# A change to a kernel

A Trainium2 kernel in Tile for eight cores. Each change is traced through the code before it is run; then its result is given, and at the end why.

## The inputs

From the reference program:

~~~python
D_MODEL = 1024
BATCH = 1
SEQ = 256
DEPTH = 1
DEC_BATCH = 1
DEC_SEQ = 2048
PAST_LEN = 128
EPS = 1e-6
POOL_WINDOWS = (2, 4, 8, 16)
POOL_GROUPS = len(POOL_WINDOWS)
POOL_WIDTH = D_MODEL
POOL_GDIM = POOL_WIDTH // POOL_GROUPS
FOUR_GROUPS = 4
FOUR_WIDTH = D_MODEL // 2
FOUR_GDIM = FOUR_WIDTH // FOUR_GROUPS
ATTN_HEADS = 4
ATTN_WIDTH = D_MODEL // 2
HEAD_DIM = ATTN_WIDTH // ATTN_HEADS
N_MEM = 256
N_BRANCH = 3
IN_SPLITS = (POOL_WIDTH, POOL_WIDTH, FOUR_WIDTH, FOUR_WIDTH, ATTN_WIDTH, ATTN_WIDTH, N_BRANCH * D_MODEL)
IN_WIDTH = sum(IN_SPLITS)
kernel_name = "gated_pool_fourier_memxattn_encoder"
_drawn_inputs = setup_float32
def setup_float32(seed: int = 0) -> dict:
    key = jax.random.key(0)
    ks = jax.random.split(key, 20)
    f32 = jnp.float32
    nrm = lambda k, shp, s: jax.random.normal(k, shp, f32) * s
    return {
        'x_prompt': nrm(ks[0], (BATCH, SEQ, D_MODEL), 1.0),
        'x_sample': nrm(ks[1], (DEC_BATCH, DEC_SEQ, D_MODEL), 1.0),
        'mem_prompt': nrm(ks[2], (BATCH, N_MEM, D_MODEL), 1.0),
        'mem_sample': nrm(ks[3], (DEC_BATCH, N_MEM, D_MODEL), 1.0),
        'norm_in': 1.0 + nrm(ks[4], (DEPTH, D_MODEL), 0.05),
        'norm_mem': 1.0 + nrm(ks[5], (DEPTH, D_MODEL), 0.05),
        'w_in': nrm(ks[6], (DEPTH, D_MODEL, IN_WIDTH), D_MODEL ** -0.5),
        'w_pool_grp': nrm(ks[7], (DEPTH, POOL_GROUPS, POOL_GDIM, POOL_GDIM), POOL_GDIM ** -0.5),
        'pool_scale': 1.0 + nrm(ks[8], (DEPTH, POOL_WIDTH), 0.05),
        'w_four_grp': nrm(ks[9], (DEPTH, FOUR_GROUPS, FOUR_GDIM, FOUR_GDIM), FOUR_GDIM ** -0.5),
        'w_kv': nrm(ks[10], (DEPTH, D_MODEL, 2 * ATTN_WIDTH), D_MODEL ** -0.5),
        'w_pool_out': nrm(ks[11], (DEPTH, POOL_WIDTH, D_MODEL), POOL_WIDTH ** -0.5),
        'w_four_out': nrm(ks[12], (DEPTH, FOUR_WIDTH, D_MODEL), FOUR_WIDTH ** -0.5),
        'w_attn_out': nrm(ks[13], (DEPTH, ATTN_WIDTH, D_MODEL), ATTN_WIDTH ** -0.5),
        'b_gate': nrm(ks[14], (DEPTH, N_BRANCH * D_MODEL), 0.1),
        'w_o': nrm(ks[15], (DEPTH, D_MODEL, D_MODEL), D_MODEL ** -0.5),
        'norm_f': 1.0 + nrm(ks[16], (D_MODEL,), 0.05),
    }
def setup_float32(seed=0):
    import zlib
    import numpy as np
    out = dict(_drawn_inputs(seed))
    spreads = {}
    factors = {'norm_mem': 8.0, 'pool_scale': 4.466, 'b_gate': 4.364}
    for name, (base, spread) in spreads.items():
        noise = np.random.default_rng([zlib.crc32(name.encode()), seed]).standard_normal(out[name].shape)
        drawn = base * np.exp(spread * noise) if base else spread * noise
        out[name] = __import__('jax').numpy.asarray(drawn.astype(out[name].dtype))
    for name, factor in factors.items():
        out[name] = (out[name] * factor).astype(out[name].dtype)
    return out
def setup_inputs():
    return {k: jnp.asarray(v).astype(jnp.bfloat16) for k, v in setup_float32(0).items()}
~~~

## The kernel

This version passes the check below.

~~~python
from contextlib import ExitStack
import numpy as np
import ml_dtypes
import concourse.bass as bass
from concourse import mybir
from concourse.expressions import smax, smin
from concourse.libnrt import PhysicalAddress, logical_to_physical_core_id
from concourse.replica_groups import get_dma_mask_from_physical
BF = mybir.dt.bfloat16
F32 = mybir.dt.float32
ALU = mybir.AluOpType
ACT = mybir.ActivationFunctionType
AX = mybir.AxisListType
GROUPS = [list(range(8))]
NP_BF = ml_dtypes.bfloat16
EPS = 1e-6
WIN = (2, 4, 8, 16)
CA, CP, CB = 0, 128, 160
NT = 288
def input_shard_spec():
    s = ("core_a", "core_b", "hbm")
    return {"mem_prompt": (None, s, None), "mem_sample": (None, s, None)}
def _bases(r):
    return 64 * r, 1024 + 64 * r, 960 - 64 * r, 1984 - 64 * r
HALO = {(0, 0): 0, (1, 0): 9, (2, 1): 18, (3, 1): 26, (0, 1): 34, (1, 1): 42, (2, 0): 50, (3, 0): 58}
def _selection_tables():
    out = np.zeros((8, 116, 116), np.float32)
    for r in range(8):
        for s, b in enumerate(_bases(r)):
            for h, (first, load) in enumerate(((b - 8, max(b - 8, 0)), (b + 64, min(b + 64, 2040)))):
                for c in range(8):
                    if 0 <= first + c < 2048:
                        out[r, HALO[s, h] + first + c - load, 16 * s + 8 * h + c] = 1
        base = min(max(32 * r - 8, 0), 208)
        for c in range(48):
            t = 32 * r - 8 + c
            if 0 <= t < 256:
                out[r, 66 + t - base, 64 + c] = 1
        n0, n1 = (8 if r else 0), 17
        if r:
            terms = ((n0, (1, 1, 1, 1)), (HALO[3, 1], (1, 1, -1, -1)), (HALO[2, 1], (1, -1, -1, 1)), (n1, (1, -1, 1, -1)))
        else:
            terms = ((n0, (1, 1, 0, 0)), (n1, (1, -1, 0, 0)), (114, (0, 0, 1, 1)), (115, (0, 0, 1, -1)))
        for row, signs in terms:
            out[r, row, 112:116] = signs
    return out.astype(NP_BF)
def _pair_table():
    p = np.arange(128)
    return np.concatenate([(p[:, None] % n == p[None, :] % n).astype(np.float32) for n in (64, 32)], axis=1)
def _dft_tables():
    S = 2048
    sc = 0.5 / np.sqrt(S * 128.0)
    n = (64 * np.arange(8)[:, None, None] + 16 * np.arange(4)[None, None, :] + np.arange(16)[None, :, None]).reshape(128, 4)
    out = np.zeros((8, 128, 4, 260), np.float32)
    alt = np.zeros((8, 128, 66), np.float32)
    for r in range(8):
        f = np.array([64 * r, 960 - 64 * r])
        ev = (f[:, None] + 2 * np.arange(33)).reshape(-1)
        od = (f[:, None] + 2 * np.arange(32) + 1).reshape(-1)
        o = 0
        for fn in (np.cos, np.sin):
            for k in (ev, od):
                out[r, :, :, o:o + len(k)] = fn(2 * np.pi * ((n[..., None] * k) % S) / S) * sc
                o += len(k)
        out[r, 0, 0, 196:260] = np.where(od % 4 == 1, sc, -sc)
        alt[r, 0] = np.where(ev % 4 == 0, sc, -sc)
    SP = 256
    scp = 0.5 / np.sqrt(SP * 128.0)
    tp = np.zeros((8, 128, 2, 64), np.float32)
    R, q = np.meshgrid(np.arange(8), np.arange(16), indexing="ij")
    for r in range(8):
        s = 32 * r + np.arange(32)
        for i in range(2):
            tok = (32 * R + 16 * i + q).reshape(-1)
            ang = 2 * np.pi * ((tok[:, None] * s[None, :]) % SP) / SP
            tp[r, :, i, :32] = np.cos(ang) * scp
            tp[r, :, i, 32:] = np.sin(ang) * scp
    return out.astype(NP_BF), alt.astype(NP_BF), tp.astype(NP_BF)
def _channel_table():
    k = np.arange(128)
    ang = 2 * np.pi * ((k[:, None] * k[None, :]) % 128) / 128
    return np.concatenate([np.cos(ang), np.sin(ang)], axis=1).astype(NP_BF)
def _edge_table():
    out = np.zeros((8, 4, 32), np.float32)
    for r in range(8):
        t = np.concatenate([64 * r + np.arange(8), 2040 - 64 * r + np.arange(8), 32 * r + np.arange(8), 32 * r + 24 + np.arange(8)])
        S = np.repeat([2048, 256], 16)
        for g, w in enumerate(WIN):
            out[r, g] = w / (np.minimum(t + w // 2, S) - np.maximum(t - w // 2, 0))
    return out
def kernel(tc, ins, outs):
    nc = tc.nc
    PEe, DV, AC, PO, SY = nc.tensor, nc.vector, nc.scalar, nc.gpsimd, nc.sync
    ORDERED = {mybir.EngineType.PE, mybir.EngineType.Activation, mybir.EngineType.DVE}
    selt = nc.inline_tensor(_selection_tables(), name="c_sel")
    dft, alt, dftp = _dft_tables()
    dftt = nc.inline_tensor(dft, name="c_dft")
    altt = nc.inline_tensor(alt, name="c_alt")
    dftpt = nc.inline_tensor(dftp, name="c_dftp")
    chant = nc.inline_tensor(_channel_table(), name="c_chan")
    edget = nc.inline_tensor(_edge_table(), name="c_edge")
    identt = nc.inline_tensor(np.eye(128, dtype=np.float32).astype(NP_BF), name="c_ident")
    pairt = nc.inline_tensor(_pair_table(), name="c_pair")
    xs_in, xp_in = ins["x_sample"], ins["x_prompt"]
    w_in = ins["w_in"]
    with ExitStack() as es:
        cst = es.enter_context(tc.sbuf_pool(name="cst", bufs=1))
        wr = es.enter_context(tc.sbuf_pool(name="wr", bufs=8))
        act = es.enter_context(tc.sbuf_pool(name="act", bufs=1))
        tmp = es.enter_context(tc.sbuf_pool(name="tmp", bufs=3))
        early_stack = ExitStack()
        ear = early_stack.enter_context(tc.sbuf_pool(name="early", bufs=1))
        psp = es.enter_context(tc.psum_pool(name="ps", bufs=8))
        def ps(dt=F32):
            return psp.tile([128, 512 if dt == F32 else 1024], dt, tag="ps", name="ps")
        def wslot():
            return wr.tile([128, 8, 512], BF, tag="w", name="w")
        def wtile(src, nk=8, after=None):
            t = wslot()
            v = t[:] if nk == 8 else t[:].rearrange("p k n -> p (k n)").rearrange("p (k n) -> p k n", k=nk)
            return behind(SY.dma_start(out=v, in_=src.rearrange("(k p) n -> p k n", p=128)), after, v)
        def behind(d, after, v=None):
            if after is not None:
                tc.add_manual_dep(d.ins, after.ins.name, mybir.DependencyInfo(mybir.DependencyClass.Sync, mybir.DependencyReason.DATA),
                                  reason="load behind the exchange")
            return v
        def win(c, after=None):
            return wtile(w_in[0, :, c * 512:(c + 1) * 512], after=after)
        xA = ear.tile([128, 1024], BF, name="xA")
        xB = ear.tile([128, 1024], BF, name="xB")
        xH = ear.tile([116, 1024], BF, name="xH")
        xP = ear.tile([128, 256], BF, name="xP")
        mem = ear.tile([128, 1024], BF, name="mem")
        sel = ear.tile([116, 116], BF, name="sel")
        ident = cst.tile([128, 128], BF, name="ident")
        vrow = ear.tile([128, 128], BF, name="vrow")
        epst = cst.tile([128, 1], F32, name="epst")
        warm = ear.tile([128, 128], BF, name="warm")
        sq0 = cst.tile([128, 1], F32, name="sq0")
        DV.memset(epst[:], EPS)
        DV.memset(warm[:], 0.0)
        DV.memset(vrow[:], 0.0)
        DV.memset(mem[64:128, :], 0.0)
        eps4 = cst.tile([128, 1], F32, name="eps4")
        DV.memset(eps4[:], 4 * EPS)
        mhalf = cst.tile([128, 1], F32, name="mhalf")
        DV.memset(mhalf[:], -0.5)
        w_pg0 = wslot()
        v_pg0 = w_in[0, :, 1024:1536].rearrange("(k p) n -> p k n", p=128)
        pid = SY.partition_id()
        AC.dma_start(out=w_pg0[:, 0:2, :], in_=v_pg0[:, 0:2, :])
        AC.dma_start(out=vrow[0:8, :], in_=ins["norm_in"][0, :].rearrange("(k p) -> k p", p=128))
        AC.activation(sq0[:], epst[:], ACT.Sqrt)
        xv = xs_in[0].rearrange("(s n) c -> s n c", s=2)
        SY.dma_start(out=xA[:], in_=xv[:, bass.ds(pid * 64, 64), :])
        SY.dma_start(out=xB[:], in_=xv[:, bass.ds(960 - pid * 64, 64), :])
        SY.dma_start(out=xP[:], in_=xp_in[0, bass.ds(pid * 32, 32), :].rearrange("r (h c) -> h r c", h=4))
        PO.dma_start(out=ident[:], in_=identt[:, :])
        pr = ear.tile([128, 128], F32, name="pr")
        PO.dma_start(out=pr[:], in_=pairt[:, 128:256])
        for k in (2, 5):
            SY.dma_start(out=w_pg0[:, k:k + 3, :], in_=v_pg0[:, k:k + 3, :])
        w_pg1 = wslot()
        w_pg = [w_pg0, w_pg1]
        for k in (0, 4):
            SY.dma_start(out=w_pg1[:, k:k + 4, :], in_=w_in[0, :, 1536:2048].rearrange("(k p) n -> p k n", p=128)[:, k:k + 4, :])
        for a, n, b in ((0, 9, smax(pid * 64 - 8, 0)), (9, 9, 1016 + pid * 64), (18, 8, 1024 - pid * 64), (26, 8, smin(2048 - pid * 64, 2040))):
            SY.dma_start(out=xH[a:a + n, :], in_=xs_in[0, bass.ds(b, n), :])
        PO.dma_start(out=xH[114:116, :], in_=xv[:, 512:513, :])
        ppid = PO.partition_id()
        for a, b in ((34, ppid * 64 + 64), (50, 952 - ppid * 64)):
            PO.dma_start(out=xH[a:a + 16, :], in_=xv[:, bass.ds(b, 8), :])
        PO.dma_start(out=xH[66:114, :], in_=xp_in[0, bass.ds(smin(smax(ppid * 32 - 8, 0), 208), 48), :])
        for nm, a, b in (("norm_mem", 8, 16), ("pool_scale", 16, 24), ("b_gate", 24, 48)):
            PO.dma_start(out=vrow[a:b, :], in_=ins[nm][0, :].rearrange("(k p) -> k p", p=128))
        w_q = win(6)
        SY.dma_start(out=sel[:], in_=selt[bass.ds(pid, 1), :, :].rearrange("o p c -> (o p) c"))
        SY.dma_start(out=mem[0:32, :], in_=ins["mem_prompt"][0, :, :])
        SY.dma_start(out=mem[32:64, :], in_=ins["mem_sample"][0, :, :])
        edge = ear.tile([128, 4, 32], F32, name="edge")
        SY.dma_start(out=edge[:], in_=edget[bass.ds(pid, 1), :, :].rearrange("o g t -> (o g t)").partition_broadcast(128))
        w_ag = win(7)
        w_fv = win(4)
        w_k = wtile(ins["w_kv"][0, :, 0:512])
        w_v = wtile(ins["w_kv"][0, :, 512:1024])
        w_pv = [win(0), win(1)]
        w_fg = win(5)
        w_mg = [win(8)]
        wg = ear.tile([128, 4, 2, 256], BF, name="wg")
        SY.dma_start(out=wg[:], in_=ins["w_pool_grp"][0].rearrange("g (i p) d -> p g i d", p=128))
        wfg = ear.tile([128, 4, 128], BF, name="wfg")
        SY.dma_start(out=wfg[:], in_=ins["w_four_grp"][0].rearrange("g p d -> p g d"))
        chan = ear.tile([128, 256], BF, name="chan")
        DT = ear.tile([128, 4, 260], BF, name="DT")
        AT = ear.tile([128, 66], BF, name="AT")
        TP = ear.tile([128, 2, 64], BF, name="TP")
        startup = tc.manual_schedule(engines=ORDERED)
        startup.__enter__()
        tA = [ps(), ps()]
        tR = [ps(), ps(), None]
        first = [ps(), ps(), ps(), ps()]
        def warm_up(n):
            for i in range(n):
                PEe.matmul(first[3][:], lhsT=warm[:], rhs=warm[:].unsqueeze(1).to_broadcast([128, 4, 128]), start=True, stop=True)
        warm_up(9)
        def square_sums(src, T, nm, n=512, between=None):
            qa, r = (ear.tile([T, 1], F32, name=f"q{i}{nm}") for i in range(2))
            ja = tmp.tile([128, 1024], BF, tag="ja", name="ja", bufs=3)
            if n:
                AC.activation(ja[0:T, 0:n], src[:, 0:n], ACT.Square, scale=1.0 / 32, accum_out=qa[:])
            if n == 1024:
                return qa, None, r
            qb = ear.tile([T, 1], F32, name=f"q2{nm}")
            DV.scalar_tensor_tensor(ja[0:T, n:1024], src[:, n:1024], 1.0 / 1024, src[:, n:1024], op0=ALU.mult, op1=ALU.mult,
                                    accum_out=qb[:])
            if between:
                between()
            DV.tensor_scalar(qb[:], qb[:], EPS, None, op0=ALU.add)
            return qa, qb, r
        def root(q, T):
            AC.activation(q[2][:], q[0][:], ACT.Sqrt, bias=(epst[0:T, :] if q[1] is None else q[1][:]))
        def pool_root(q, T, nm):
            r = ear.tile([T, 1], F32, name="rp" + nm)
            PO.tensor_scalar(q[0][:], q[0][:], EPS, None, op0=ALU.add)
            PO.tensor_tensor(r[:], q[0][:], mhalf[0:T, :], op=ALU.pow)
            return r
        def scale_rows(src, q):
            DV.reciprocal(q[2][:], q[2][:])
            DV.tensor_scalar(src[:], src[:], q[2][:], None, op0=ALU.mult)
        vec = cst.tile([128, 8], F32, name="vec")
        xt = act.tile([128, 8, NT], BF, name="xt")
        xh = ear.tile([128, 8, 116], BF, name="xh")
        xs = ear.tile([128, 8, 368], BF, name="xs")
        def transposes(src, d, n):
            ts = []
            for h in range(2):
                t = ps()
                for kk in range(4):
                    k = 4 * h + kk
                    PEe.matmul(t[:, kk * n:(kk + 1) * n], lhsT=src[:, k * 128:(k + 1) * 128], rhs=d, start=True, stop=True)
                ts.append(t[:, 0:4 * n].rearrange("p (k c) -> p k c", k=4))
            return ts
        R0, RN = CP, NT - CP
        def diag(r, nm):
            d = ear.tile([128, 128], BF, name="d" + nm)
            DV.tensor_scalar(d[:], ident[:], r[:], None, op0=ALU.mult)
            return d
        def evac(k, t, c0, n, act):
            if act:
                AC.activation(xt[:, k, c0:c0 + n], t, ACT.Copy, scale=vec[:, k:k + 1])
            else:
                DV.tensor_scalar(xt[:, k, c0:c0 + n], t, vec[:, k:k + 1], None, op0=ALU.mult)
        def first_tiles(ks, c0, n):
            for k in ks:
                for m, t in enumerate(first):
                    PEe.matmul(t[:, c0:c0 + n], lhsT=w_pg[0][:, k, m * 128:(m + 1) * 128], rhs=xt[:, k, c0:c0 + n], start=k == 0, stop=k == 7)
        def rest(k):
            bank, o = (k % 2, k // 2) if k < 6 else (2, k - 6)
            return tR[bank][:, o * RN:(o + 1) * RN]
        def transpose_rest(ks):
            for k in ks:
                if k == 6:
                    tR[2] = ps()
                t = rest(k)
                PEe.matmul(t[:, 32:RN], lhsT=xB[:, k * 128:(k + 1) * 128], rhs=dB[:], start=True, stop=True)
                PEe.matmul(t[:, 0:32], lhsT=xP[:, (k % 2) * 128:(k % 2 + 1) * 128], rhs=dP[:, (k // 2) * 32:(k // 2 + 1) * 32], start=True, stop=True)
        PEe.matmul(tR[0][:, 488:496], lhsT=vrow[0:8, :], rhs=ident[0:8, 0:8], start=True, stop=True)
        qA = square_sums(xA, 128, "A", n=608, between=lambda: DV.tensor_copy(vec[:], tR[0][:, 488:496]))
        root(qA, 128)
        DV.reciprocal(qA[2][:], qA[2][:])
        dA = diag(qA[2], "A")
        warm_up(4)
        def early(k):
            return tR[1 - k][:, 0:128] if k < 2 else tA[k % 2][:, (k // 2) * 128:(k // 2 + 1) * 128]
        def evac_a(k, act):
            evac(k, early(k), 0, 128, act)
        for k in (0, 1, 2, 4, 6, 3, 5, 7):
            PEe.matmul(early(k), lhsT=xA[:, k * 128:(k + 1) * 128], rhs=dA[:], start=True, stop=True)
        qB = square_sums(xB, 128, "B", n=704, between=lambda: evac_a(0, False))
        evac_a(1, True)
        qP = ear.tile([128, 1], F32, name="qP")
        jP = tmp.tile([128, 1024], BF, tag="ja", name="ja", bufs=3)
        AC.activation(jP[:, 0:256], xP[:], ACT.Square, scale=1.0 / 32, accum_out=qP[:])
        first_tiles((0, 1), 0, 128)
        sP = tR[0]
        PEe.matmul(sP[:, 480:481], lhsT=pr[:], rhs=qP[:], start=True, stop=True)
        rP = ear.tile([128, 1], F32, name="rP")
        for k in (2, 3, 4, 6):
            evac_a(k, k % 2 == 1)
        root(qB, 128)
        AC.activation(rP[:], sP[:, 480:481], ACT.Sqrt, bias=epst[:])
        DV.reciprocal(qB[2][:], qB[2][:])
        DV.reciprocal(rP[:], rP[:])
        dB = diag(qB[2], "B")
        dP = diag(rP, "P")
        evac_a(5, True)
        evac_a(7, True)
        first_tiles((2, 3, 4, 6, 5), 0, 128)
        transpose_rest(range(6))
        transpose_rest(range(6, 8))
        first_tiles((7,), 0, 128)
        for k in range(8):
            evac(k, rest(k), R0, RN, k in (1, 3, 5))
        first_tiles(range(8), R0, RN)
        AC.activation(sq0[:], epst[:], ACT.Tanh)
        def norm_late(src, T, nm):
            r = pool_root(square_sums(src, T, nm, n=1024), T, nm)
            DV.tensor_scalar(src, src, r[:], None, op0=ALU.mult)
        def halos():
            for h, t in enumerate(transposes(xH, sel[:], 116)):
                DV.tensor_tensor(xh[:, 4 * h:4 * h + 4, :], t, vec[:, 4 * h:4 * h + 4].unsqueeze(2).to_broadcast([128, 4, 116]), op=ALU.mult)
        fp = ear.tile([128, 2, 8, 128], BF, name="fp")
        ft = ear.tile([128, 8, 368], BF, tag="sums", name="sums", bufs=2)
        ft = ft[:].rearrange("p k c -> p (k c)")[:, 0:2016].rearrange("p (i k c) -> p i k c", i=4, k=8)
        def halves(t):
            return t.rearrange("p k (s c) -> p k s c", s=2)
        def fold_pairs(i, op):
            a, b = halves(xt[:, :, CA:CA + 128]), halves(xt[:, :, CB:CB + 128])
            for s in range(2):
                DV.tensor_tensor(ft[:, 2 * i + s, :, :], a[:, :, s, 1:64], b[:, :, 1 - s, 63:0:-1], op=op)
        def fold(i, op):
            fv = ft.rearrange("p (q s) k c -> p s k q c", q=2)
            DV.tensor_tensor(halves(fp[:, i, :, :])[:, :, :, 1:64], fv[:, 0], fv[:, 1], op=op)
            DV.tensor_copy(halves(fp[:, i, :, :])[:, :, :, 0],
                           xh[:, :, 112:116].rearrange("p k (q a) -> p k q a", a=2)[:, :, :, i])
        xsv = xs[:, :, 0:320].rearrange("p k (s c) -> p k s c", s=4)
        def segments(i):
            c0 = (CA, CB)[i]
            DV.tensor_copy(xsv[:, :, 2 * i:2 * i + 2, 8:72], xt[:, :, c0:c0 + 128].rearrange("p k (s c) -> p k s c", s=2))
        def seg_halos():
            hv = xh[:, :, 0:64].rearrange("p k (s h c) -> p k s h c", s=4, h=2)
            for h, c in ((0, 0), (1, 72)):
                DV.tensor_copy(xsv[:, :, :, c:c + 8], hv[:, :, :, h, :])
            DV.tensor_copy(xs[:, :, 320:368], xh[:, :, 64:112])
        fills = [None, None, lambda: (segments(0), segments(1)), lambda: norm_late(xH[:], 116, "H"), None, lambda: fold_pairs(0, ALU.add),
                 lambda: (norm_late(mem[0:64, :], 64, "M"), fold_pairs(1, ALU.subtract)), halos]
        def proj(w, m):
            t = ps()
            for k in range(8):
                PEe.matmul(t[:, 0:NT], lhsT=w[:, k, m * 128:(m + 1) * 128], rhs=xt[:, k, :], start=k == 0, stop=k == 7)
            return t
        def silu2(dst, t):
            th = tmp.tile([128, NT], F32, tag="th", name="th")
            AC.activation(th[:], t[:, 0:NT], ACT.Tanh, scale=0.5)
            DV.scalar_tensor_tensor(dst, th[:], 1.0, t[:, 0:NT], op0=ALU.add, op1=ALU.mult)
        Us = ear.tile([128, 2, 512], BF, name="Us")
        Up = ear.tile([32, 512], BF, name="Up")
        pp = act.tile([128, 8, NT], BF, name="pp")
        vecm = cst.tile([128, 48], F32, name="vecm")
        mnT = ear.tile([128, 8, 64], BF, name="mnT")
        Ks = ear.tile([128, 256], BF, name="Ks")
        Vs = ear.tile([64, 512], BF, name="Vs")
        def fourier_u():
            for i in range(2):
                t = ps()
                for k in range(8):
                    PEe.matmul(t[:], lhsT=fp[:, i, k, :], rhs=w_fv[:, k, :], start=k == 0, stop=k == 7)
                last = AC.copy(Us[:, i, :], t[:])
            return last
        def fourier_up():
            t = ps()
            for k in range(8):
                for h in range(4):
                    PEe.matmul(t[h * 32:(h + 1) * 32, 0:128], lhsT=xt[:, k, CP:CP + 32], rhs=w_fv[:, k, h * 128:(h + 1) * 128],
                               start=k == 0, stop=k == 7, tile_position=(0, h * 32))
            for h in range(4):
                last = AC.copy(Up[:, h * 128:(h + 1) * 128], t[h * 32:(h + 1) * 32, 0:128])
            return last
        sums, dw = {-1: xs}, {}
        G = act.tile([128, 8, 3, NT], BF, name="G")
        gv = G[:].rearrange("p j b t -> p (j b t)")
        def window(g):
            a, st = sums[g - 1], max(1, 2 ** g)
            L = 368 - 2 ** (g + 1) + 1
            b = ear.tile([128, 8, 368], BF, tag="sums", name="sums", bufs=2)
            DV.tensor_tensor(b[:, :, 0:L], a[:, :, 0:L], a[:, :, st:st + L], op=ALU.add)
            sums[g] = b
        def scaled(g):
            dw[g] = (gv[:, g * 8 * NT:(g + 1) * 8 * NT].rearrange("p (k t) -> p k t", k=8) if g < 3
                     else ear.tile([128, 8, NT], BF, name="dw3")[:])
            AC.mul(dw[g], xt[:], float(WIN[g]))
        def deviation(g):
            hw, a = WIN[g] // 2, sums[g]
            for e, s0 in enumerate((8, 304, 328, 352)):
                DV.tensor_tensor(a[:, :, s0 - hw:s0 - hw + 8], a[:, :, s0 - hw:s0 - hw + 8],
                                 edge[:, g, 8 * e:8 * e + 8].unsqueeze(1).to_broadcast([128, 8, 8]), op=ALU.mult)
            for c0, s0 in ((CA, 8), (CB, 168)):
                d = dw[g][:, :, c0:c0 + 128].rearrange("p k (s c) -> p k s c", s=2)
                DV.tensor_tensor(d, a[:, :, s0 - hw:s0 - hw + 160].rearrange("p k (s c) -> p k s c", s=2)[:, :, :, 0:64], d, op=ALU.subtract)
            d = dw[g][:, :, CP:CP + 32]
            DV.tensor_tensor(d, a[:, :, 328 - hw:360 - hw], d, op=ALU.subtract)
        def pool(g):
            for i in range(2):
                c = 2 * g + i
                t = ps()
                for k in range(8):
                    PEe.matmul(t[:, 0:NT], lhsT=w_pv[c // 4][:, k, (c % 4) * 128:(c % 4 + 1) * 128], rhs=dw[g][:, k, :], start=k == 0, stop=k == 7)
                AC.mul(pp[:, c, :], t[:, 0:NT], 1.0 / WIN[g])
        def mem_rows():
            vps2 = ps()
            PEe.matmul(vps2[:, 0:48], lhsT=vrow[:], rhs=ident[:, 0:48], start=True, stop=True)
            DV.tensor_copy(vecm[:, 8:16], vps2[:, 8:16])
            DV.tensor_scalar(vecm[:, 16:48], vps2[:, 16:48], 0.5, None, op0=ALU.mult)
            t = ps()
            for k in range(8):
                PEe.matmul(t[:, k * 64:(k + 1) * 64], lhsT=mem[:, k * 128:(k + 1) * 128], rhs=ident[:, 0:64], start=True, stop=True)
            DV.tensor_tensor(mnT[:], t[:].rearrange("p (k m) -> p k m", k=8),
                             vecm[:, 8:16].unsqueeze(2).to_broadcast([128, 8, 64]), op=ALU.mult)
        def kv():
            t = ps()
            for h in range(4):
                for k in range(8):
                    PEe.matmul(t[:, h * 64:(h + 1) * 64], lhsT=w_k[:, k, h * 128:(h + 1) * 128], rhs=mnT[:, k, :], start=k == 0, stop=k == 7)
            AC.copy(Ks[:], t[:, 0:256])
            t = ps()
            for k in range(8):
                for h in range(2):
                    PEe.matmul(t[h * 64:(h + 1) * 64, 0:256], lhsT=mnT[:, k, :], rhs=w_v[:, k, h * 256:(h + 1) * 256],
                               start=k == 0, stop=k == 7, tile_position=(0, h * 64))
            for h in range(2):
                last = AC.mul(Vs[:, h * 256:(h + 1) * 256], t[h * 64:(h + 1) * 64, 0:256], 0.5)
            return last
        spg = act.tile([128, 8, NT], BF, name="spg")
        def second_tiles(c):
            ts = [ps(), ps()]
            for k in range(8):
                for m, t in enumerate(ts):
                    PEe.matmul(t[:, 0:NT], lhsT=w_pg[1][:, k, (c - 4 + m) * 128:(c - 3 + m) * 128], rhs=xt[:, k, :], start=k == 0, stop=k == 7)
            return ts
        for c in range(8):
            if c in (4, 6):
                first += second_tiles(c)
            silu2(spg[:, c, :], first[c])
            if fills[c]:
                fills[c]()
        qT = act.tile([128, 4, NT], BF, name="qT")
        qside = [lambda: (seg_halos(), fold(0, ALU.add), fold(1, ALU.subtract), scaled(0)), lambda: (mem_rows(), window(0)), lambda: window(1),
                 lambda: (deviation(0), scaled(1))]
        for h in range(4):
            AC.mul(qT[:, h, :], proj(w_q, h)[:, 0:NT], float(128 ** -0.5))
            qside[h]()
        sag = act.tile([128, 4, NT], BF, name="sag")
        side = [lambda: None, lambda: (window(2), scaled(2)), lambda: deviation(1), lambda: (window(3), scaled(3))]
        for h in range(4):
            silu2(sag[:, h, :], proj(w_ag, h))
            side[h]()
        startup.__exit__(None, None, None)
        Uall = ear.tile([128, 8, 1024], BF, name="Uall")
        Upall = ear.tile([128, 2, 512], BF, name="Upall")
        Kall = ear.tile([128, 8, 256], BF, name="Kall")
        Vall = ear.tile([128, 4, 512], BF, name="Vall")
        with tc.collective(replica_groups=GROUPS, shared_outs=[Uall[:], Upall[:], Kall[:], Vall[:]], sems=4) as cc:
            late = tc.manual_schedule(engines=ORDERED)
            late.__enter__()
            deviation(2)
            deviation(3)
            fourier_u()
            kv()
            us = fourier_up()
            late.__exit__(None, None, None)
            i2 = cc.remote_dma_broadcast_einops(Kall[:], Ks[:], remote_sem=cc.sems[2], repeat="R p c -> S p R c")
            i3 = cc.remote_dma_broadcast_einops(Vall[:], Vs[:], remote_sem=cc.sems[3], repeat="R (i p) c -> S (R p) i c", sizes={"i": 4})
            i1 = cc.remote_dma_broadcast_einops(Upall[:], Up[:], remote_sem=cc.sems[1], repeat="R (i p) c -> S (R p) i c", sizes={"i": 2})
            i0 = cc.remote_dma_broadcast_einops(Uall[:], Us[:].rearrange("p i c -> p (i c)"), remote_sem=cc.sems[0], repeat="R (j p) c -> S (R p) j c", sizes={"j": 8})
            w_mg.append(win(9, after=us))
            behind(SY.dma_start(out=DT[:], in_=dftt[bass.ds(pid, 1)].rearrange("o p i s -> (o p) i s")), us)
            behind(SY.dma_start(out=AT[:], in_=altt[bass.ds(pid, 1)].rearrange("o p s -> (o p) s")), us)
            behind(SY.dma_start(out=TP[:], in_=dftpt[bass.ds(pid, 1)].rearrange("o p i s -> (o p) i s")), us)
            behind(SY.dma_start(out=chan[:], in_=chant[:, :]), us)
            w_mg += [win(10 + i, after=us) for i in range(4)]
            for g in range(4):
                pool(g)
            cc.wait_inc(cc.sems[2], i2, acquire=[Kall[:]])
            cc.wait_inc(cc.sems[3], i3, acquire=[Vall[:]])
            cc.wait_inc(cc.sems[0], i0, acquire=[Uall[:]])
            cc.wait_inc(cc.sems[1], i1, acquire=[Upall[:]])
        sfg = act.tile([128, 4, NT], BF, name="sfg")
        za, zb, zc = spg, sfg, sag
        CW = act.tile([128, 3, 4, 128], BF, name="CW")
        def job_za(c):
            g, d2 = c // 2, c % 2
            t = ps()
            for i in range(2):
                PEe.matmul(t[:, 0:NT], lhsT=wg[:, g, i, d2 * 128:(d2 + 1) * 128], rhs=pp[:, 2 * g + i, :], start=i == 0, stop=i == 1)
            DV.scalar_tensor_tensor(za[:, c, :], t[:, 0:NT], vecm[:, 16 + c:17 + c], spg[:, c, :], op0=ALU.mult, op1=ALU.mult)
        Kv = Kall[:].rearrange("p r (h m) -> p r h m", h=4)
        blocks = ((CA, 128, 2), (CB, 128, 2), (CP, 32, 0))
        PN, PT = {}, {}
        def softmax(t, nh):
            nm = tmp.tile([128, 2], F32, tag="nm", name="nm")
            DV.tensor_reduce(nm[:, 0:nh], t[:, 0:nh * 256].rearrange("p (h m) -> p h m", h=nh), axis=AX.X, op=ALU.max, negate=True)
            pe = tmp.tile([128, 2, 256], BF, tag="pe", name="pe")
            rs = tmp.tile([128, 2], F32, tag="rs", name="rs")
            for hh in range(nh):
                AC.activation(pe[:, hh, :], t[:, hh * 256:(hh + 1) * 256], ACT.Exp, bias=nm[:, hh:hh + 1], accum_out=rs[:, hh:hh + 1])
            DV.reciprocal(rs[:, 0:nh], rs[:, 0:nh])
            for hh in range(nh):
                DV.tensor_scalar(pe[:, hh, :], pe[:, hh, :], rs[:, hh:hh + 1], None, op0=ALU.mult)
            return pe
        def job_s(n):
            bi, hp = n // 2, n % 2
            c0, T, i0 = blocks[bi]
            t = ps()
            nh = 2 if T == 128 else 4
            for hh in range(nh):
                h = hp * 2 + hh
                keys = Kv[:, :, h, i0 * 16:i0 * 16 + 32].rearrange("p r (i m) -> p i r m", i=2)
                if T == 128:
                    PEe.matmul(t[:, hh * 256:(hh + 1) * 256], lhsT=qT[:, h, c0:c0 + T], rhs=keys, start=True, stop=True)
                else:
                    PEe.matmul(t[h * 32:(h + 1) * 32, 0:256], lhsT=qT[:, h, c0:c0 + T], rhs=keys, start=True, stop=True, tile_position=(0, h * 32))
            PN[n] = softmax(t, 2 if T == 128 else 1)
        def job_t(n):
            nh = 2 if n < 4 else 1
            tt = ps(BF)
            for a in range(2 * nh):
                PEe.transpose(tt[:, a * 128:(a + 1) * 128], PN[n][:, a // 2, (a % 2) * 128:(a % 2 + 1) * 128], ident[:])
            pt = act.tile([128, 2 * nh, 128], BF, name=f"pt{n}")
            AC.copy(pt[:], tt[:, 0:256 * nh].rearrange("p (a t) -> p a t", a=2 * nh))
            PT[n] = pt
        def job_pv(h):
            t = ps()
            for bi, (c0, T, i0) in enumerate(blocks):
                for i in range(2):
                    PEe.matmul(t[:, c0:c0 + T], lhsT=Vall[:, i0 + i, h * 128:(h + 1) * 128], rhs=PT[2 * bi + h // 2][:, (h % 2) * 2 + i, :] if T == 128 else PT[4][:, i, h * 32:(h + 1) * 32],
                               start=i == 0, stop=i == 1)
            DV.tensor_tensor(zc[:, h, :], t[:, 0:NT], sag[:, h, :], op=ALU.mult)
        def job_cw():
            for i in range(2):
                t = ps()
                for g in range(4):
                    PEe.matmul(t[:, g * 128:(g + 1) * 128], lhsT=chan[:, i * 128:(i + 1) * 128], rhs=wfg[:, g, :], start=True, stop=True)
                tv = t[:].rearrange("p (g d) -> p g d", g=4)
                AC.copy(CW[:, i, :, :], tv)
                if i == 1:
                    AC.mul(CW[:, 2, :, :], tv, -1.0)
        Uv = Uall[:].rearrange("p (q i) (a c) -> p q i a c", q=2, a=2)
        PQ = {}
        PARTS = ((0, 0, 0, 66), (0, 1, 66, 64), (1, 0, 130, 66), (1, 1, 196, 64))
        def job_d(g):
            gs = slice(g * 128, (g + 1) * 128)
            t = ps()
            for q, a, o, n in PARTS:
                for i in range(4):
                    PEe.matmul(t[:, o:o + n], lhsT=Uv[:, q, i, a, gs], rhs=DT[:, i, o:o + n], start=i == 0, stop=i == 3 and o > 0)
                if o == 0:
                    PEe.matmul(t[:, 0:66], lhsT=Uv[:, 1, 0, 0, gs], rhs=AT[:], start=False, stop=True)
            for i in range(2):
                PEe.matmul(t[:, 260:324], lhsT=Upall[:, i, gs], rhs=TP[:, i, :], start=i == 0, stop=i == 1)
            pq = tmp.tile([128, 324], BF, tag="pq", name="pq", bufs=2)
            pv = pq[:, 0:260].rearrange("p (q f k) -> p q f k", q=2, f=2)
            tv = t[:, 0:260].rearrange("p (q c) -> p q c", q=2)
            AC.copy(pv[:, :, :, 0:65:2], tv[:, :, 0:66].rearrange("p q (f m) -> p q f m", f=2))
            AC.copy(pv[:, :, :, 1:64:2], tv[:, :, 66:130].rearrange("p q (f m) -> p q f m", f=2))
            AC.copy(pq[:, 260:324], t[:, 260:324])
            PQ[g] = pq
        def job_ch(g):
            pq, y = PQ[g], ps()
            PEe.matmul(y[:, 0:130], lhsT=CW[:, 0, g, :], rhs=pq[:, 0:130], start=True, stop=True)
            PEe.matmul(y[:, 130:260], lhsT=CW[:, 1, g, :], rhs=pq[:, 130:260], start=True, stop=True)
            PEe.matmul(y[:, 260:292], lhsT=CW[:, 0, g, :], rhs=pq[:, 260:292], start=True, stop=False)
            PEe.matmul(y[:, 260:292], lhsT=CW[:, 2, g, :], rhs=pq[:, 292:324], start=False, stop=True)
            q = tmp.tile([128, 130], F32, tag="dq", name="dq", bufs=2)
            v = tmp.tile([128, 2, 128], F32, tag="dv", name="dv", bufs=2)
            AC.copy(q[:], y[:, 130:260])
            yv, qv = (x.rearrange("p (f k) -> p f k", f=2) for x in (y[:, 0:130], q[:]))
            vv = v[:].rearrange("p f (h c) -> p f h c", h=2)
            DV.tensor_tensor(vv[:, :, 0, :], yv[:, :, 0:64], qv[:, :, 0:64], op=ALU.subtract)
            for f in range(2):
                DV.tensor_tensor(vv[:, f, 1, :], yv[:, 1 - f, 64:0:-1], qv[:, 1 - f, 64:0:-1], op=ALU.add)
            for i, c0 in ((0, CA), (1, CB)):
                DV.tensor_tensor(zb[:, g, c0:c0 + 128], v[:, i, :], sfg[:, g, c0:c0 + 128], op=ALU.mult)
            DV.tensor_tensor(zb[:, g, CP:CP + 32], y[:, 260:292], sfg[:, g, CP:CP + 32], op=ALU.mult)
        def main_g(i):
            br, j = i // 8, i % 8
            t = proj(w_mg[br * 2 + j // 4], j % 4)
            AC.activation(G[:, j, br, :], t[:, 0:NT], ACT.Tanh, scale=0.5, bias=vecm[:, 24 + i:25 + i])
        mains = [lambda h=h: silu2(sfg[:, h, :], proj(w_fg, h)) for h in range(4)]
        mains += [lambda i=i: main_g(i) for i in range(24)]
        Z, S_, T_, V_, D_, C_ = ([(f, i) for i in range(n)] for f, n in
                                 ((job_za, 8), (job_s, 5), (job_t, 5), (job_pv, 4), (job_d, 4), (job_ch, 4)))
        CWJ = [(lambda _: job_cw(), 0)]
        jobs = [[Z[0]], [Z[1]], [Z[2], Z[3]], [S_[0]], [Z[4], S_[1]], [S_[2]], [Z[5], T_[0]], [Z[6], S_[3]], [T_[1]], [S_[4]], [T_[2]], [T_[3]], CWJ,
                [T_[4]], [V_[0]], [D_[0]], [D_[1]], [C_[0], V_[1]], [D_[2]], [C_[1], V_[2]], [D_[3]], [C_[2], V_[3]], [], [C_[3]],
                [], [Z[7]], [], []]
        assert len(jobs) == len(mains)
        for n, m in enumerate(mains):
            m()
            for f, i in jobs[n] if n < len(jobs) else ():
                f(i)
        tc.keep_in_program_order(AC.activation(sq0[:], epst[:], ACT.Sqrt))
        early_stack.close()
        lat = es.enter_context(tc.sbuf_pool(name="late", bufs=1, reuse_waits="tile"))
        w_po = [wtile(ins["w_pool_out"][0, :, h * 512:(h + 1) * 512]) for h in range(2)]
        w_fo = wtile(ins["w_four_out"][0], nk=4)
        w_ao = wtile(ins["w_attn_out"][0], nk=4)
        w_o = [wtile(ins["w_o"][0, :, h * 512:(h + 1) * 512]) for h in range(2)]
        units = {"A0": (CA, 64, 2, 0), "A1": (CA + 64, 64, 2, 1024), "P": (CP, 32, 4, 0), "B0": (CB, 64, 2, 960),
                 "B1": (CB + 64, 32, 4, 1984), "B2": (CB + 96, 32, 4, 2016)}
        DOWN = ("B0", "B1", "B2")
        rows = {nm: pid * 32 if nm == "P" else u[3] + pid * (-64 if nm in DOWN else 64) for nm, u in units.items()}
        xr, land = {}, {}
        nf = lat.tile([128, 512], BF, name="nf")
        nfp = lat.tile([128, 256], BF, name="nfp")
        id2 = lat.tile([128, 128], BF, name="id2")
        DV.tensor_scalar(id2[:], ident[:], 2.0, None, op0=ALU.mult)
        pair = lat.tile([128, 256], F32, name="pair")
        SY.dma_start(out=pair[:], in_=pairt[:, :])
        for h in range(2):
            SY.dma_start(out=nf[h * 64:(h + 1) * 64, :], in_=ins["norm_f"][h * 512:(h + 1) * 512].partition_broadcast(64))
        for h in range(4):
            SY.dma_start(out=nfp[h * 32:(h + 1) * 32, :], in_=ins["norm_f"][h * 256:(h + 1) * 256].partition_broadcast(32))
        for nm, (c0, T, nh, u0) in units.items():
            W = 1024 // nh
            src = (xp_in if nm == "P" else xs_in)[0, bass.ds(rows[nm], T), :]
            xr[nm] = lat.tile([128, W], BF, name="xr" + nm)
            for h in range(nh):
                SY.dma_start(out=xr[nm][h * T:(h + 1) * T, :], in_=src[:, h * W:(h + 1) * W])
        mT = lat.tile([128, 8, NT], BF, name="mT")
        for i, nms in enumerate((("A0", "A1"), ("B0", "P", "B1"), ("B2",))):
            lt, p0 = lat.tile([128, 8, 1024], BF, name=f"land{i}"), 0
            for nm in nms:
                land[nm] = lt[p0:p0 + units[nm][1], :, :]
                p0 += units[nm][1]
        out_p, out_s = outs[0], outs[1]
        is0 = pid == 0
        def outproj(c0, T, js, parts=1):
            jn = 2 if T == 64 else 1
            for j in js:
                t = ps()
                for jj in range(jn):
                    jc = j + jj
                    o = jj * 3 * T
                    ja = slice((jc % 4) * 128, (jc % 4 + 1) * 128)
                    jf = slice(jc * 128, (jc + 1) * 128)
                    for k in range(8):
                        PEe.matmul(t[:, o:o + T], lhsT=w_po[jc // 4][:, k, ja], rhs=za[:, k, c0:c0 + T], start=k == 0, stop=k == 7)
                    for k in range(4):
                        PEe.matmul(t[:, o + T:o + 2 * T], lhsT=w_fo[:, k, jf], rhs=zb[:, k, c0:c0 + T], start=k == 0, stop=k == 3)
                    for k in range(4):
                        PEe.matmul(t[:, o + 2 * T:o + 3 * T], lhsT=w_ao[:, k, jf], rhs=zc[:, k, c0:c0 + T], start=k == 0, stop=k == 3)
                t3 = tmp.tile([128, 480], BF, tag="t3", name="t3")
                t3v = t3[:, 0:jn * 3 * T].rearrange("p (j b t) -> p j b t", j=jn, b=3)
                tv = t[:, 0:jn * 3 * T].rearrange("p (j b t) -> p j b t", j=jn, b=3)
                s = tmp.tile([128, 160], BF, tag="s3", name="s3")
                sv = s[:, 0:jn * T].rearrange("p (j t) -> p j t", j=jn)
                n = T // parts
                cols = [slice(i * n, (i + 1) * n) for i in range(parts)]
                for c in cols:
                    DV.scalar_tensor_tensor(t3v[:, :, :, c], G[:, j:j + jn, :, c0 + c.start:c0 + c.stop], 1.0, tv[:, :, :, c], op0=ALU.add, op1=ALU.mult)
                for c in cols:
                    DV.tensor_tensor(sv[:, :, c], t3v[:, :, 0, c], t3v[:, :, 1, c], op=ALU.add)
                for c in cols:
                    DV.tensor_tensor(mT[:, j:j + jn, c0 + c.start:c0 + c.stop], sv[:, :, c], t3v[:, :, 2, c], op=ALU.add)
        LATE = ("B0", "B1", "B2")
        OWN = ("B1", "B2")
        Y = {}
        def final_steps(nm, ks):
            c0, T, nh, _ = units[nm]
            W = 1024 // nh
            if nm not in Y:
                Y[nm] = [ps()]
                if nm in LATE:
                    PEe.matmul(Y[nm][0][:, 0:W], lhsT=id2[:], rhs=xr[nm][:], start=True, stop=False)
            for k in ks:
                for h in range(nh):
                    a = h * W
                    PEe.matmul(Y[nm][0][h * T:(h + 1) * T, 0:W], lhsT=mT[:, k, c0:c0 + T], rhs=w_o[a // 512][:, k, a % 512:a % 512 + W],
                               start=k == 0 and nm not in LATE, stop=k == 7, tile_position=(0, h * T))
        def final_sums(nm, scaled=True):
            nh = units[nm][2]
            W = 1024 // nh
            jk = tmp.tile([128, 1024], BF, tag="ja", name="ja", bufs=3)
            qq = lat.tile([128, 1], F32, name="qq" + nm)
            y = lat.tile([128, 512], F32, tag="y", name="y", bufs=3)
            t = Y[nm][0]
            if nm not in LATE:
                DV.scalar_tensor_tensor(y[:, 0:W], xr[nm][:], 2.0, t[:, 0:W], op0=ALU.mult, op1=ALU.add)
            AC.activation(jk[:, 0:W], (t if nm in LATE else y)[:, 0:W], ACT.Square, scale=1.0 / 64, accum_out=qq[:])
            Y[nm] = [t, y, qq]
            if nm in LATE and scaled:
                final_scaled(nm)
        def final_scaled(nm):
            nh = units[nm][2]
            DV.tensor_tensor(Y[nm][1][:, 0:1024 // nh], Y[nm][0][:, 0:1024 // nh], (nf if nh == 2 else nfp)[:], op=ALU.mult)
        def final_mm(nm):
            final_steps(nm, range(8))
            final_sums(nm)
        def final_root(nm):
            nh = units[nm][2]
            t2 = ps()
            PEe.matmul(t2[:, 0:1], lhsT=pair[:, 0:128] if nh == 2 else pair[:, 128:256], rhs=Y[nm][2][:], start=True, stop=True)
            r = lat.tile([128, 1], F32, name="rf" + nm)
            AC.activation(r[:], t2[:, 0:1], ACT.Sqrt, bias=eps4[:], scale=4.0)
            DV.reciprocal(r[:], r[:])
            Y[nm].append(r)
        def final_norm(nm):
            nh = units[nm][2]
            if len(Y[nm]) < 4:
                final_root(nm)
            _, y, _, r = Y[nm]
            o = lat.tile([128, 1024 // nh], BF, name="o" + nm)
            if nm in LATE:
                DV.tensor_scalar(o[:], y[:, 0:1024 // nh], r[:], None, op0=ALU.mult)
            else:
                DV.scalar_tensor_tensor(o[:], y[:, 0:1024 // nh], r[:], (nf if nh == 2 else nfp)[:], op0=ALU.mult, op1=ALU.mult)
            return o
        def slot(nm, r):
            return 7 - r if nm in DOWN else r
        def deliver(cc, sent, landed):
            for arm in tc.SwitchCoreId([mybir.EngineType.Pool], n=128):
                rank = arm.logical % 8
                first = arm.logical - rank
                root = PhysicalAddress.from_phys(logical_to_physical_core_id(first, arm.node_id_4), node_id=arm.node_id_4)
                if rank:
                    mask = get_dma_mask_from_physical(arm.pa.phys, root.phys)
                    for sem, nm, o in sent:
                        c0, T, nh, u0 = units[nm]
                        W = 1024 // nh
                        pieces = [([o[h * T:(h + 1) * T, :]],
                                   [bass.Dst(land[nm][:, slot(nm, rank), h * W:(h + 1) * W], rid=root.rid, pnc=root.pnc, write_sem=sem.sem)])
                                  for h in range(nh)]
                        cc.remote_dma_fused([bass.RemoteDMATransfer(dma_engine_mask=mask, pieces=pieces)])
                else:
                    if sent:
                        cc.wait_entry_barrier(synchronizes=[land[nm] for _, nm, _ in sent])
                    n = sum(bin(get_dma_mask_from_physical(logical_to_physical_core_id(first + q, arm.node_id_4), root.phys)).count("1")
                            for q in range(1, 8))
                    for sem, nm, o in landed:
                        cc.wait_inc(sem, n, acquire=[land[nm]])
            for sem, nm, o in landed:
                c0, T, nh, u0 = units[nm]
                if nm == "P":
                    d = out_p[0].rearrange("(r p) c -> p r c", p=32)
                else:
                    d = out_s[0, 512 * (u0 // 512):512 * (u0 // 512) + 512, :].rearrange("(r p) c -> p r c", p=64)[u0 % 64:u0 % 64 + T]
                W = 1024 // nh
                if nm in OWN:
                    SY.dma_start(out=d, in_=land[nm], cond=is0)
                else:
                    for h in range(nh):
                        SY.dma_start(out=d[:, slot(nm, 0), h * W:(h + 1) * W], in_=o[h * T:(h + 1) * T, :], cond=is0)
                    peers = slice(0, 7) if nm in DOWN else slice(1, 8)
                    SY.dma_start(out=d[:, peers, :], in_=land[nm][:, peers, :], cond=is0)
        with tc.collective(replica_groups=GROUPS, shared_outs=[land[nm] for nm in units], sems=6) as cc:
            sem = dict(zip(units, cc.sems))
            def out_(nm):
                return sem[nm], nm, final_norm(nm)
            def own(unit, copies):
                _, nm, o = unit
                for h, copy in enumerate(copies):
                    if copy:
                        copy(land[nm][:, slot(nm, 0), h * 256:(h + 1) * 256], o[h * 32:(h + 1) * 32, :])
            with tc.manual_schedule(engines=ORDERED):
                outproj(CA, 160, range(8))
                outproj(CB, 64, (0,))
                final_mm("A0")
                final_mm("A1")
                final_mm("P")
                sA0 = out_("A0")
                deliver(cc, [sA0], [sA0])
                outproj(CB, 64, (2,))
                sA1 = out_("A1")
                deliver(cc, [sA1], [sA1])
                sP = out_("P")
                deliver(cc, [sP], [sP])
                outproj(CB, 64, (4, 6))
                outproj(CB + 64, 64, (0,))
                final_mm("B0")
                outproj(CB + 64, 64, (2,))
                sB0 = out_("B0")
                deliver(cc, [sB0], [sB0])
                outproj(CB + 64, 64, (4,))
                outproj(CB + 64, 64, (6,), parts=2)
                final_steps("B1", ())
                final_steps("B2", ())
                final_steps("B1", range(6))
                final_steps("B2", range(2))
                final_steps("B1", range(6, 8))
                final_sums("B1")
                final_steps("B2", range(2, 6))
                final_root("B1")
                final_steps("B2", range(6, 8))
                final_sums("B2", scaled=False)
                sB1 = out_("B1")
                final_scaled("B2")
                own(sB1, (DV.tensor_copy,) * 3)
                final_root("B2")
                own(sB1, (None,) * 3 + (AC.copy,))
                deliver(cc, [sB1], [sB1])
                sB2 = out_("B2")
                own(sB2, (DV.tensor_copy, DV.tensor_copy, DV.tensor_copy, AC.copy))
                deliver(cc, [sB2], [sB2])
~~~

## The check

Each version is built for the chip and then run in the instruction-level simulator with its race detector on. The run must end, and the outputs must be finite and agree with the reference within bounds. A version can fail by a data race, a semaphore race, a deadlock, NaN or inf, wrong values, a read of memory that it has not written, or a refusal by the build. The simulator fills memory that was never written with NaN and refuses most reads of bytes that still belong to an earlier tile. Tile gives a tile its slot at its first write; tiles of one tag take their slots in the order in which the code first writes them, while other ready work may be reordered; a deadlock over slots is found when the kernel is built.

## Change 1, to the kernel above

~~~diff
--- before.py
+++ after.py
@@ -281,11 +281,11 @@
         qP = ear.tile([128, 1], F32, name="qP")
         jP = tmp.tile([128, 1024], BF, tag="ja", name="ja", bufs=3)
         AC.activation(jP[:, 0:256], xP[:], ACT.Square, scale=1.0 / 32, accum_out=qP[:])
-        first_tiles((0, 1), 0, 128)
+        first_tiles((0, 1, 2), 0, 128)
         sP = tR[0]
         PEe.matmul(sP[:, 480:481], lhsT=pr[:], rhs=qP[:], start=True, stop=True)
         rP = ear.tile([128, 1], F32, name="rP")
-        for k in (2, 3, 4, 6):
+        for k in (2, 4, 3, 6):
             evac_a(k, k % 2 == 1)
         root(qB, 128)
         AC.activation(rP[:], sP[:, 480:481], ACT.Sqrt, bias=epst[:])
@@ -295,7 +295,7 @@
         dP = diag(rP, "P")
         evac_a(5, True)
         evac_a(7, True)
-        first_tiles((2, 3, 4, 6, 5), 0, 128)
+        first_tiles((4, 3, 6, 5), 0, 128)
         transpose_rest(range(6))
         transpose_rest(range(6, 8))
         first_tiles((7,), 0, 128)
~~~

### Trace

1. The diff, hunk by hunk.
 - Hunk 1a: `first_tiles((0, 1), 0, 128)` becomes `first_tiles((0, 1, 2), 0, 128)`. It touches `w_pg[0][:, 2, :]`, `xt[:, 2, 0:128]` and columns 0:128 of the four `first` banks.
 - Hunk 1b: the evacuation loop goes from `(2, 3, 4, 6)` to `(2, 4, 3, 6)`. It touches `tA[0]`, `tA[1]`, `xt` and `vec`.
 - Hunk 2: `first_tiles((2, 3, 4, 6, 5), 0, 128)` becomes `first_tiles((4, 3, 6, 5), 0, 128)`, over the same buffers.

2. Coverage of the sum. The k values for columns 0:128 are now 0, 1, 2, then 4, 3, 6, 5, then 7. All eight appear once, `start=k == 0` is on the first and `stop=k == 7` on the last. The set of terms is therefore whole; k=2 has moved to the earlier call, and k=3 and k=4 have changed places.

3. The PSUM flags. Each matmul of `first_tiles` writes `t[:, 0:128]` of one `first` bank. The PSUM page of the Trainium skill says that a first matmul clears the written-bits of the whole bank over its quadrants. Between k=0 and k=7 no other start touches these four banks: `transpose_rest` writes `tR`, and `sP` is `tR[0]`. The region at `R0` starts only in `first_tiles(range(8), R0, RN)`, after k=7. No partial sum is lost.

4. The weight for k=2. `AC.dma_start(out=w_pg0[:, 0:2, :]` loads k 0 and 1. The loop `for k in (2, 5)` loads 2:5 and 5:8, so row 2 is loaded by the first SY transfer, written in the code ahead of the matmul. Tile makes the matmul wait for it. This operand is valid, though later to arrive than rows 0 and 1.

5. Who writes `xt[:, 2, 0:128]` before the moved read? `xt` is made by `act.tile([128, 8, NT], BF, name="xt")`, with no memset. Its writers go through `evac`. In code order:
 - `between=lambda: evac_a(0, False)` inside `square_sums(xB, ...)` writes `xt[:, 0, 0:128]`.
 - `evac_a(1, True)` writes `xt[:, 1, 0:128]`.
 - Then comes `first_tiles((0, 1, 2), 0, 128)`.
 - Only afterwards does the loop `for k in (2, 4, 3, 6)` run `evac_a(2, False)`, on VectorE.

6. The new call by hand.
 - Trip k=0: four matmuls read `xt[:, 0, 0:128]`, written.
 - Trip k=1: four matmuls read `xt[:, 1, 0:128]`, written.
 - Trip k=2: four matmuls, m 0 to 3, read `rhs=xt[:, 2, 0:128]`, per partition elements 576 to 703 of `xt`. The earlier writes cover elements 0 to 127 and 288 to 415. Nothing covers 576 to 703.

7. Could the builder move the write ahead of the read? Dependencies are tracked from the order of accesses, so a read followed by a write becomes a write-after-read edge: `evac_a(2)` waits for the matmuls. `startup = tc.manual_schedule(engines=ORDERED)` also holds the PE, Activation and DVE streams in code order. The PE stream reaches the k=2 read with no wait on a writer, because none precedes it. The bytes are read unwritten on every schedule.

8. Does something valid lie there by chance? `act` is its own pool, opened outside `early_stack` and kept open by `es`, and `xt` has its single slot. No earlier tile shares these bytes, so they are never-written memory, which the simulator holds as NaN. The later `evac_a(2)` writes good values, but hunk 2 took k=2 from the later call, so no matmul reads them into these columns.

9. Does the edge lead to a hang? `evac_a(2)` waits for the k=2 matmuls; those wait on `w_pg0` and the earlier evacuations only. `early(2)` in `tA[0]` was computed before. No cycle forms.

10. The reorder `(2, 4, 3, 6)`. `k % 2 == 1` still sends 3 to ScalarE and 2, 4, 6 to VectorE. VectorE still runs 2, 4, 6 in that order; k=3 reads `tA[1]` and 2, 4, 6 read `tA[0]`, so the banks stay apart by engine. In hunk 2, k = 4, 3, 6 and 5 are all evacuated before the call. These parts close.

11. Weighing. One fault stands: the k=2 matmuls read `xt[:, 2, 0:128]` ahead of its only writer, on every schedule. NaN in `first[0..3]`, hence in `spg` chunks 0 to 3, would be its consequence. The forecast is a failure at the read of never-written memory, with NaN as the form it may be reported in.

Verdict before the run: it reads memory that it has not written, or goes out of bounds (chance of passing: 2 in 100).

### Result

The version read memory that it had not written, or went out of bounds.

~~~text
concourse.bass_interp.WorkerFailure: Worker process crashed during simulation: 1 (exit code 1), 2 (exit code 1), 3 (exit code 1), 4 (exit code 1), 5 (exit code 1), 6 (exit code 1), 7 (exit code 1), 8 (exit code 1)
Worker 1 raised RuntimeError: Attempt to read data for sbuf tensor xt_212 (id: 39) accessed memory that's uninitialized
(The other workers' errors are in this exception's `raised`, and on stderr.)
~~~

## Trying a fix

Steps 5 and 6 found it. The message names `xt_212`, the tile `xt`, read uninitialized: the k=2 trip of `first_tiles((0, 1, 2), 0, 128)`. A repair needs `evac_a(2, False)` ahead of that call, so the k=2 terms stay early.

~~~diff
--- before.py
+++ after.py
@@ -282,9 +282,10 @@
         jP = tmp.tile([128, 1024], BF, tag="ja", name="ja", bufs=3)
         AC.activation(jP[:, 0:256], xP[:], ACT.Square, scale=1.0 / 32, accum_out=qP[:])
+        evac_a(2, False)
         first_tiles((0, 1, 2), 0, 128)
         sP = tR[0]
         PEe.matmul(sP[:, 480:481], lhsT=pr[:], rhs=qP[:], start=True, stop=True)
         rP = ear.tile([128, 1], F32, name="rP")
-        for k in (2, 4, 3, 6):
+        for k in (4, 3, 6):
             evac_a(k, k % 2 == 1)
         root(qB, 128)
~~~

`evac_a(2, False)` now writes `xt[:, 2, 0:128]` before its reader. Its source in `tA[0]` and the scales in `vec` are already written, so no wait cycle arises. Chunks 4, 3 and 6 keep their engines and precede the later call. No tile is added and each chunk is still evacuated once. The remaining risk is a second fault that the unwritten read hid, or rounding from the new order of the sum; both look small. Chance of passing: 95 in 100.

The patched version passed the check.

The run confirms that the patched version passes the check; it was not run on a chip. The patch cures the fault and keeps k=2 in the first call. It also brings an ordering that the kernel did not have: the `sP` matmul, behind k=2 on TensorE, now also comes after `evac_a(2, False)`. A separate `first_tiles((2,), 0, 128)` after `sP` and that evacuation would be another place to mend. No run tested the reordering to 4, 3, 6 alone.

## Why change 1 failed

The check can fail a version that reads memory it has not written, so the `rhs` of a matmul, as here, needs an earlier write of the same bytes. Tile takes the dependencies from the order of the accesses in the code. Before the change the call that read k=2 stood after the whole evacuation loop, and that order protected it.

A chip would be harmed (not run): the matmuls would take whatever bytes SBUF held into the sums of `first`, and hunk 2 had removed the later, correct k=2 term.

The trace in hindsight. The forecast was right. Steps 5 and 6 decided it, and they hold. The message settles the doubt left in step 11, whether the fault shows as the read itself or as NaN: the read is refused. The patched version keeps the weight read at k=2 and the order 4, 3, 6, and it passes, which agrees with steps 4 and 10 in the simulator.

To carry over. When a read is moved earlier, as with one k index of a matmul here, check that a write of every byte it reads still stands ahead of it in the code. Tile makes a read wait for the writes that stand before it, not for one that stands after it.
